# A change to a kernel

A Trainium2 kernel in raw Bass. Each change is traced through the code before it is run; then its result is given, and at the end why.

## The inputs

From the reference program:

~~~python
D_MODEL = 1024
BATCH = 1
SEQ = 256
DEPTH = 2
HEAD_DIM = 64
N_Q_HEADS = 8
N_KV_HEADS = 2
GQA_GROUP = N_Q_HEADS // N_KV_HEADS
ATTN_WIDTH = N_Q_HEADS * HEAD_DIM
KV_WIDTH = N_KV_HEADS * HEAD_DIM
WINDOW = 128
BLOCK = 128
CONV_WIDTH = D_MODEL - ATTN_WIDTH
CONV_KERNEL = 31
IN_PROJ_WIDTH = ATTN_WIDTH + 2 * KV_WIDTH + 2 * CONV_WIDTH
D_FF_DENSE = 2816
N_EXPERTS = 8
TOP_K = 2
D_FF_EXPERT = 3584
N_DENSE = (DEPTH + 1) // 2
N_MOE = DEPTH // 2
NORM_EPS = 1e-6
kernel_name = "hybrid_swa_sink_conformer_moe"
_drawn_inputs = setup_inputs
def setup_inputs(seed: int = 0) -> dict:
    key = jax.random.key(seed)
    ks = jax.random.split(key, 24)
    f32 = jnp.float32
    nrm = lambda k, shape, scale: jax.random.normal(k, shape, f32) * scale
    return {
        "x": nrm(ks[0], (BATCH, SEQ, D_MODEL), 1.0),
        "attn_norm_g": 1.0 + nrm(ks[1], (DEPTH, D_MODEL), 0.02),
        "w_in": nrm(ks[2], (DEPTH, D_MODEL, IN_PROJ_WIDTH), D_MODEL ** -0.5),
        "q_norm_g": 1.0 + nrm(ks[3], (DEPTH, HEAD_DIM), 0.02),
        "k_norm_g": 1.0 + nrm(ks[4], (DEPTH, HEAD_DIM), 0.02),
        "sinks": nrm(ks[5], (DEPTH, N_Q_HEADS), 0.5),
        "conv_w": nrm(ks[6], (DEPTH, CONV_KERNEL, CONV_WIDTH), CONV_KERNEL ** -0.5),
        "conv_b": nrm(ks[7], (DEPTH, CONV_WIDTH), 0.02),
        "conv_ln_g": 1.0 + nrm(ks[8], (DEPTH, CONV_WIDTH), 0.02),
        "conv_ln_b": nrm(ks[9], (DEPTH, CONV_WIDTH), 0.02),
        "w_out": nrm(ks[10], (DEPTH, D_MODEL, D_MODEL), D_MODEL ** -0.5),
        "ffn_norm_g": 1.0 + nrm(ks[11], (DEPTH, D_MODEL), 0.02),
        "dense_w_gate": nrm(ks[12], (N_DENSE, D_MODEL, D_FF_DENSE), D_MODEL ** -0.5),
        "dense_w_up": nrm(ks[13], (N_DENSE, D_MODEL, D_FF_DENSE), D_MODEL ** -0.5),
        "dense_w_down": nrm(ks[14], (N_DENSE, D_FF_DENSE, D_MODEL), D_FF_DENSE ** -0.5),
        "w_router": nrm(ks[15], (N_MOE, D_MODEL, N_EXPERTS), D_MODEL ** -0.5),
        "moe_w_gate": nrm(ks[16], (N_MOE, N_EXPERTS, D_MODEL, D_FF_EXPERT), D_MODEL ** -0.5),
        "moe_w_up": nrm(ks[17], (N_MOE, N_EXPERTS, D_MODEL, D_FF_EXPERT), D_MODEL ** -0.5),
        "moe_w_down": nrm(ks[18], (N_MOE, N_EXPERTS, D_FF_EXPERT, D_MODEL), D_FF_EXPERT ** -0.5),
    }
def setup_inputs(seed=0):
    import zlib
    import numpy as np
    out = dict(_drawn_inputs(seed))
    spreads = {}
    factors = {'q_norm_g': 3.058, 'k_norm_g': 5.324, 'sinks': 2.879}
    for name, (base, spread) in spreads.items():
        noise = np.random.default_rng([zlib.crc32(name.encode()), seed]).standard_normal(out[name].shape)
        drawn = base * np.exp(spread * noise) if base else spread * noise
        out[name] = __import__('jax').numpy.asarray(drawn.astype(out[name].dtype))
    for name, factor in factors.items():
        out[name] = (out[name] * factor).astype(out[name].dtype)
    return out
~~~

## The kernel

This version passes the check below. Parts that the changes do not touch are left out, as marked.

~~~python
from contextlib import ExitStack
import concourse.bass as bass
from concourse import mybir
F32 = mybir.dt.float32
F32R = mybir.dt.float32r
I32 = mybir.dt.int32
BF16 = mybir.dt.bfloat16
ALU = mybir.AluOpType
ACT = mybir.ActivationFunctionType
AX = mybir.AxisListType
P = 128
WINDOW = 128
# ... lines 13 to 15 left out
TERMS = ((0, 0), (0, 1), (1, 0))
def hybrid_trunk(nc, x, attn_norm_g, w_in, q_norm_g, k_norm_g, sinks, conv_w, conv_b, conv_ln_g,
                 conv_ln_b, w_out, ffn_norm_g, dense_w_gate, dense_w_up, dense_w_down,
                 w_router, moe_w_gate, moe_w_up, moe_w_down, out):
    _, S, D = x.shape
    L, _, IN_W = w_in.shape
    HD = q_norm_g.shape[1]
    NH = sinks.shape[1]
    TAPS, CW = conv_w.shape[1], conv_w.shape[2]
    AW = NH * HD
    KVW = (IN_W - AW - 2 * CW) // 2
    NKV = KVW // HD
    DFF = dense_w_gate.shape[2]
    NE, EFF = moe_w_gate.shape[1], moe_w_gate.shape[3]
    NB = S // P
    KC = D // P
# ... lines 32 to 47 left out
    assert NB == 2 and KC == 8 and CC == 4 and HD == 64 and NKV == 2 and NH == 8 and L == 2
# ... lines 49 to 59 left out
    with ExitStack() as ctx:
        def sb(name, shape, dt=F32):
            return ctx.enter_context(nc.sbuf_tensor(name, shape, dt))
        def sem(name):
            return ctx.enter_context(nc.semaphore(name))
# ... lines 65 to 68 left out
        hT_both = sb("hT_both", [P, 2 * KC * S], F32R)
        cat = [sb("cat_high", [P, KC, S], F32R), sb("cat_low", [P, KC, S], F32R)]
# ... lines 71 to 102 left out
        wr = sb("wr", [P, KC, QUAD])
        gcols = sb("gcols", [P, 2 * L * KC])
# ... lines 105 to 141 left out
        ps = ctx.enter_context(nc.psum_tensor("ps", [P, 8, 512], F32))
# ... lines 143 to 148 left out
        GAIN = (0, L * KC, KC, L * KC + KC)
# ... lines 150 to 157 left out
        ln_sq = h_flat[:, 0:CC * S].rearrange("p (c t) -> p c t", c=CC)
        ln_sd = h_flat[:, D:D + S]
        ln_r = h_flat[:, D + S:D + 2 * S]
        ln_total = [gnorm[:, 0, n * S:(n + 1) * S] for n in range(2)]
        ln_pairs = gnorm[:, 0, 2 * S:4 * S].rearrange("p (c t) -> p c t", c=2)
        k_sq = work_a[:, 0:NB * KVW].rearrange("p (b n) -> p b n", b=NB)
        kdup = work_a[:, 512:1024].rearrange("p (b g r d) -> p b g r d", b=NB, g=NKV, r=2)
        kT = work_a[:, 1024:1536].rearrange("p (g t) -> p g t", g=NKV)
        qT = work_a[:, 2048:3072].rearrange("p (j t) -> p j t", j=HP)
        hT_pair = hT_both[:, :].rearrange("p (k n t) -> p k n t", k=KC, n=2)
        hT = [hT_pair[:, :, n, :] for n in range(2)]
        act_part = [act_both[:, n * 1024:(n + 1) * 1024].rearrange("p (u f) -> p u f", u=2) for n in range(2)]
        hrep = [t[:, 0:4 * SPAN].bitcast(F32).rearrange("p (g s) -> p g s", g=4) for t in (act_both, hT_both)]
        tap_rows = work_b[:, 0:L * P].rearrange("n (l m) -> n l m", l=L)
        VEC = 3 * L * CC
        vec_rows = work_b[0:VEC + 2 * L, L * P:(L + 1) * P]
        gain_rows = work_b[0:2 * L * KC, 3 * P:4 * P]
        wconv = [t[:, b, :].rearrange("p (i g m) -> p i g m", i=TG, g=4) for t in (gnorm, h_td) for b in range(2)]
        pT = work_a[:, :].rearrange("p (m h q) -> p m h q", m=3, h=NH)
        sc1 = work_b[:, :].rearrange("p (h s) -> p h s", h=NH)
        scores = [sc0[:, :, :], sc1]
        onehot = work_b[:, 0:NB * NE * P].rearrange("p (b e c) -> p b e c", b=NB, e=NE)
        hT_plain = work_a[:, 0:KC * S].rearrange("p (k t) -> p k t", k=KC)
        lgT = work_a[:, 2048:2048 + S]
        xrows = sc0[:, :, :].rearrange("p h s -> p (h s)")[:, 0:D]
        fetched_rows = sc0[:, :, :].rearrange("p h s -> p (h s)")[:, 0:D + 8]
        row_rstd = sc0[:, :, :].rearrange("p h s -> p (h s)")[:, 0:S]
        diag = sc0[:, :, :].rearrange("p h s -> p (h s)")[:, S:2 * S].rearrange("p (b t) -> p b t", b=NB)
        y_sb = work_a[:, 0:D]
        silu_t = work_a[:, 2048:2560]
        prod_t = work_a[:, 2560:3072]
        xg = [t.rearrange("p k (r c) -> p k r c", r=2) for t in hT]
        y_part = [hT_both[:, n * D:(n + 1) * D] for n in range(2)]
        x_loaded = [sem("x_loaded0"), sem("x_loaded1")]
        half_projected = sem("half_projected")
        gain_ready = sem("gain_ready")
        second_half_low = sem("second_half_low")
        diag_done = sem("diag_done")
        rstd_spread = sem("rstd_spread")
        rstd_copied = sem("rstd_copied")
        val_scaled = sem("val_scaled")
        gate_scaled = sem("gate_scaled")
        dense_scaled = sem("dense_scaled")
        gate_taken = sem("gate_taken")
        up_taken = sem("up_taken")
        ident_ready = sem("ident_ready")
        gain_spread = sem("gain_spread")
        part_landed = [sem(f"part_landed{n}") for n in range(2)]
        half_high_done = sem("half_high_done")
        half_low_done = sem("half_low_done")
        consts_loaded = sem("consts_loaded")
        taps_loaded = sem("taps_loaded")
        sinks_loaded = sem("sinks_loaded")
        gain_rows_loaded = sem("gain_rows_loaded")
        gain_loaded = sem("gain_loaded")
        landed = [sem(f"landed{i}") for i in range(RAW_RING)]
        slot_claimed = sem("slot_claimed")
        w_high_done = sem("w_high_done")
        w_low_done = sem("w_low_done")
        w_used = sem("w_used")
        pool_consts = sem("pool_consts")
        dve_consts = sem("dve_consts")
        prm_turned = sem("prm_turned")
        prm_ready = sem("prm_ready")
        sq_done = sem("sq_done")
        rms_done = sem("rms_done")
        rstd_done = sem("rstd_done")
        h_done = sem("h_done")
        h_turned = sem("h_turned")
        hT_high_done = sem("hT_high_done")
        hT_low_done = sem("hT_low_done")
        sig_done = sem("sig_done")
        glu_done = sem("glu_done")
        first_replicated = sem("first_replicated")
        second_replicated = [sem(f"second_replicated{n}") for n in range(3)]
        SECOND = ((0, 6), (6, 11), (11, 16))
        wconv_built = sem("wconv_built")
        conv_done = sem("conv_done")
        conv_copied = sem("conv_copied")
        qk_sq_done = sem("qk_sq_done")
        v_done = sem("v_done")
        qk_ss_done = sem("qk_ss_done")
        qk_rms_done = sem("qk_rms_done")
        qk_step = sem("qk_step")
        qk_turned = sem("qk_turned")
        qkT_done = sem("qkT_done")
        scored = sem("scored")
        biased = sem("biased")
# ... lines 246 to 351 left out
        def shifted_copy(half, j, g):
            start = 2 * half * PITCH + j
            return (hrep[half][QUAD * j:QUAD * (j + 1), g, :],
# ... lines 355 to 357 left out
        def _(sp):
# ... lines 359 to 364 left out
            def front(l):
                b = S_FRONT[l]
                def channels(half, m):
                    col = (VAL, GATE)[m] + half * CW // 2
                    load(b + CHANNEL_SLOT[half, m], w_in_v[l, :, :, col:col + CW // 2], 8)
# ... lines 370 to 393 left out
            def replicate_second(l):
# ... lines 395 to 397 left out
                for n, (first, end) in enumerate(SECOND):
                    sp.wait_ge(second_replicated[n], 16 * (end - first) * (l + 1))
# ... lines 400 to 402 left out
            def dense_down(s, row):
                load(s, dd_v[:, row:row + 2, :], 2)
            def gate_up(s, e, g, i, per, half=(0, 1)):
                for n in half:
# ... lines 407 to 412 left out
            def expert_steps(s, experts, following, i, per):
                groups = [(e, g) for e in experts for g in range(EG)]
                for n, (e, g) in enumerate(groups):
# ... lines 416 to 421 left out
            def constants():
                for r, v in enumerate((conv_b, conv_ln_g, conv_ln_b)):
                    sp.dma_start(vec_rows[L * CC * r:L * CC * (r + 1), :], v.rearrange("l (c p) -> (l c) p", p=P)).then_inc(consts_loaded, 16)
                for r in range(2):
                    for n, g in enumerate((q_norm_g, k_norm_g)):
                        sp.dma_start(vec_rows[VEC + n * L:VEC + (n + 1) * L, r * HD:(r + 1) * HD], g).then_inc(consts_loaded, 16)
# ... lines 428 to 435 left out
            for f in range(DG - 1):
                dense_gate_up(S_DENSE + 2 + 3 * f, 256 * (f + 1))
                dense_down(S_DENSE + 4 + 3 * f, 2 * f)
            dense_down(S_DENSE + 3 * DG - 1, 2 * (DG - 1))
# ... lines 440 to 448 left out
            for n, (hf, t) in enumerate(((0, 0), (0, 1), (1, 0), (1, 1))):
                sp.wait_ge(combined, 5 + n)
                sp.dma_start(out_v[:, t, hf * 512:(hf + 1) * 512], xr[:, t, hf * 512:(hf + 1) * 512]).then_inc(out_stored, 16)
            sp.wait_ge(out_stored, 16 * 2 * NB)
        @block.gpsimd
        def _(pool):
# ... lines 455 to 485 left out
            def conv(l):
                pool.wait_ge(sq_done, 8 * l + 2)
                pool.wait_ge(hT_low_done, 2 * KC * l + KC)
# ... lines 489 to 556 left out
            def pick(rows, t):
# ... lines 558 to 561 left out
                link(pool.tensor_copy(rows[:, :, :], row_f[:, :, :]))
# ... lines 563 to 567 left out
            pool.tensor_tensor(wr[:, :, 0:NE], wr[:, :, 0:NE], gcols[:, GAIN[3]:GAIN[3] + KC].unsqueeze(2).to_broadcast([P, KC, NE]), ALU.mult).then_inc(router_scaled, 1)
# ... lines 569 to 599 left out
            def fetch_rows(rows, done, fetched):
                for n, (b, r) in enumerate(ROWS):
                    if done + n:
                        pool.wait_ge(combined, done + n)
                    pool.indirect_dma_start(out=xrows[:, :], out_offset=None, in_=y_dram[:, :],
                                            in_offset=bass.IndirectOffsetOnAxis(ap=rows[:, r, b:b + 1], axis=0)).then_inc(fetched, 16)
# ... lines 606 to 616 left out
        def _(act):
            def high(s, i=None, per=0):
                act.wait_ge(landed[s % RAW_RING], at(i, per // RAW_RING * 16, 16 * (s // RAW_RING + 1)))
                if s >= PART_RING:
                    act.wait_ge(w_used, at(i, per, s - PART_RING + 1))
                act.activation(w_part[0][:, s % PART_RING, :], raw[:, s % RAW_RING, :], ACT.Copy).then_inc(w_high_done, 1)
            def turned_high(q, ks):
                for k in ks:
                    act.wait_ge(h_turned, KC // 2 * q + turned_bank(k) + 1)
                    if k % 4 > 1:
                        act.wait_ge(hT_low_done, KC * q + k - 1)
                    act.activation(hT[0][:, k, :], turned(k), ACT.Copy,
                                   scale=gcols[:, GAIN[q] + k:GAIN[q] + k + 1]).then_inc(hT_high_done, 1)
            def opening():
                def high_part(s, n):
                    part = slice(n * SLOT // 4, (n + 1) * SLOT // 4)
# ... lines 633 to 656 left out
            def norm(q, slots, split=True):
# ... lines 658 to 662 left out
                if split:
                    turned_high(q, range(KC // 2))
                if not split:
                    for j in range(2):
                        act.wait_ge(h_turned, KC // 2 * q + j + 1)
# ... lines 668 to 672 left out
                if not split:
                    act.wait_ge(routed, 1)
                    act.activation(lgT, ps[:, 4, 0:S], ACT.Copy).then_inc(lgT_ready, 1)
                    act.wait_ge(h_turned, KC // 2 * q + 3)
# ... lines 677 to 679 left out
                if split:
                    turned_high(q, range(KC // 2, KC))
# ... lines 682 to 685 left out
                for slot in slots:
                    high(slot)
# ... lines 688 to 697 left out
            def front(l):
# ... lines 699 to 707 left out
                def gate(half):
                    act.wait_ge(gate_scaled, 2 * l + half + 1)
                    act.activation(sig[half], sig[half], ACT.Sigmoid).then_inc(sig_done, 1)
# ... lines 711 to 715 left out
                act.wait_ge(w_used, b + Q_SLOT + 2)
# ... lines 717 to 720 left out
                act.wait_ge(w_used, b + KV_SLOT + 1)
# ... lines 722 to 727 left out
                act.activation(qkr[:, :], qkss[:, :], ACT.Sqrt, scale=1.0 / HD, bias=eps_t[:, :]).then_inc(qk_rms_done, 1)
# ... lines 729 to 783 left out
            def act_copy(n, k, i, per_n):
                act.wait_ge(act_turned, at(i, per_n, n + k + 1))
                act.activation(act_part[0][:, k % 2, :], ps[:, 2, :], ACT.Copy).then_inc(act_high_done, 1)
            def expert_steps(s, n, e, experts, following, i, pers):
                per_s, per_n, per_e = pers
                for k in range(experts * EG):
# ... lines 790 to 793 left out
                    first = i is None and k == 0
                    if not first and (not last or i is not None):
                        act_copy(n, k, i, per_n)
                    if not last:
                        high(t + 3, i, per_s)
                        if first:
                            act_copy(n, k, i, per_n)
                        act.wait_ge(w_used, at(i, per_s, t + 2))
# ... lines 802 to 813 left out
                    if i is None and last:
                        for hf in range(2):
                            act.wait_ge(y_half, hf + 1)
                            act.activation(y_part[0][:, hf * 512:(hf + 1) * 512], ps[:, 4 + hf, :], ACT.Copy).then_inc(y_high_done, 1)
                    elif k % EG == EG - 1:
                        x_ = e + k // EG
                        act.wait_ge(w_used, at(i, per_s, t + (2 if last else 6)))
                        act.wait_ge(y_free, at(i, per_e, x_ + 1))
                        act.activation(y_sb, ps[:, 4:6, :].rearrange("p a n -> p (a n)"), ACT.Copy).then_inc(y_copied, 1)
            for n, g in enumerate((attn_norm_g, ffn_norm_g)):
                act.dma_start(gain_rows[n * L * KC:(n + 1) * L * KC, :], g.rearrange("l (k p) -> (l k) p", p=P)).then_inc(gain_rows_loaded, 16)
# ... lines 825 to 837 left out
            act.activation(act_part[0][:, 0, :], prod_t, ACT.Copy).then_inc(act_high_done, 1)
            high(b + 4)
            for f in range(DG - 1):
# ... lines 841 to 847 left out
                act.activation(act_part[0][:, 1 - u, :], prod_t, ACT.Copy).then_inc(act_high_done, 1)
# ... lines 849 to 855 left out
            for n, k in enumerate(BY_BANK):
                act.wait_ge(first_gathered, n // 2 + 1)
                act.activation(xg[0][:, k, 0, :], first_rows(k), ACT.Copy, scale=gcols[:, GAIN[3] + k:GAIN[3] + k + 1]).then_inc(first_high_done, 1)
            act.wait_ge(first_high_done, KC)
# ... lines 860 to 864 left out
            act.wait_ge(w_used, S_MOE + 2)
# ... lines 866 to 869 left out
            def one_pass(e, m):
# ... lines 871 to 874 left out
                act.wait_ge(w_used, at(m, OVER, S_OVER + 2))
# ... lines 876 to 881 left out
        def _(dve):
# ... lines 883 to 891 left out
            def low_half(s, n):
                dve.wait_ge(w_high_done, s + 1)
                part = slice(n * SLOT // 2, (n + 1) * SLOT // 2)
                dve.tensor_tensor(w_part[1][:, s % PART_RING, part], raw[:, s % RAW_RING, part], w_part[0][:, s % PART_RING, part],
                                  ALU.subtract).then_inc((second_half_low, w_low_done)[n], 1)
            def turned_low(q, ks):
                for k in ks:
                    dve.wait_ge(hT_high_done, KC * q + k + 1)
                    dve.scalar_tensor_tensor(out=hT[1][:, k, :], in0=turned(k), scalar=gcols[:, GAIN[q] + k:GAIN[q] + k + 1],
                                             in1=hT[0][:, k, :], op0=ALU.mult, op1=ALU.subtract).then_inc(hT_low_done, 1)
# ... lines 902 to 913 left out
            HALVES = [(b, slice(h * D // 2, (h + 1) * D // 2)) for b in range(NB) for h in range(2)]
            def add_rows(q, n):
                b, cols = HALVES[n]
                if n < 3:
                    dve.wait_ge(half_projected, 3 * (q - 1) + n + 1)
                else:
                    dve.wait_ge(w_used, (S_DENSE, S_FRONT[1], S_MOE)[q - 1])
                y = ps[:, 4 + 2 * b:6 + 2 * b, :].rearrange("p a n -> p (a n)")[:, cols]
                if q == 2:
                    dve.scalar_tensor_tensor(out=xr[:, b, cols], in0=y, scalar=rstd[:, 1, b:b + 1], in1=xr[:, b, cols],
                                             op0=ALU.mult, op1=ALU.add).then_inc(x_added, 1)
                else:
                    dve.tensor_tensor(xr[:, b, cols], xr[:, b, cols], y, ALU.add).then_inc(x_added, 1)
            def opening():
                dve.wait_ge(gain_spread, 1)
                dve.tensor_copy(gcols[:, :], ps[:, 6, 0:2 * L * KC]).then_inc(gain_ready, 1)
                def low_part(s, n):
                    part = slice(n * SLOT // 4, (n + 1) * SLOT // 4)
# ... lines 932 to 945 left out
            def norm(q, s):
# ... lines 947 to 950 left out
                turned_low(q, range(2, KC))
# ... lines 952 to 955 left out
            def norm_for_routing():
# ... lines 957 to 960 left out
                dve.wait_ge(h_turned, KC // 2 * 3 + 4)
# ... lines 962 to 969 left out
            def scale_rows(n):
                for b, cols in HALVES[n:n + 1]:
                    dve.scalar_tensor_tensor(out=h_td[:, b, cols], in0=xr[:, b, cols], scalar=rstd[:, 3, b:b + 1],
                                             in1=gnorm[:, 1, cols], op0=ALU.mult, op1=ALU.mult).then_inc(h_done, 1)
# ... lines 974 to 993 left out
            def front(l):
# ... lines 995 to 1000 left out
                def scale_val(half):
                    dve.wait_ge(w_used, b + CHANNEL_SLOT[half, 0] + 1)
                    dve.wait_ge(rstd_copied, 2 * l + 1)
                    by_row_rstd(hpad[:, 2 * half:2 * half + 2, PAD:PAD + S], ps[:, 4 + half, :].rearrange("p (c t) -> p c t", c=2)).then_inc(val_scaled, 1)
                def scale_gate(half):
                    dve.wait_ge(w_used, b + CHANNEL_SLOT[half, 1] + 1)
                    by_row_rstd(sig[half], ps[:, 6 + half, :].rearrange("p (c t) -> p c t", c=2)).then_inc(gate_scaled, 1)
                def glu(half):
                    dve.wait_ge(val_scaled, 2 * l + half + 1)
                    dve.wait_ge(sig_done, 2 * l + half + 1)
                    dve.tensor_tensor(hpad[:, 2 * half:2 * half + 2, PAD:PAD + S], hpad[:, 2 * half:2 * half + 2, PAD:PAD + S],
                                      sig[half], ALU.mult).then_inc(glu_done, 1)
# ... lines 1013 to 1016 left out
                if l == 0:
# ... lines 1018 to 1020 left out
                    dve.tensor_scalar(qkg[:, 0, :], ps[:, 3, L * P + VEC:L * P + VEC + L], HD ** -0.5, None, ALU.mult).then_inc(prm_ready, 1)
# ... lines 1022 to 1028 left out
                dve.tensor_reduce(qkss_b[:, :, 0:NH], q_sq.rearrange("p b (h d) -> p b h d", d=HD), AX.X, ALU.add).then_inc(qk_ss_done, 1)
                low(b + 7)
                dve.wait_ge(qk_sq_done, 4 * l + 4)
                dve.tensor_reduce(qkss_b[:, :, NH:], k_sq.rearrange("p b (h d) -> p b h d", d=HD), AX.X, ALU.add).then_inc(qk_ss_done, 1)
# ... lines 1033 to 1035 left out
                kr = qkr_b[:, :, NH:].unsqueeze(3).to_broadcast([P, NB, NKV, HD])
                k_ps = ps[:, 2, :].rearrange("p (b m d) -> p b m d", b=NB, d=HD)[:, :, 0:NKV, :]
                for r in range(2):
                    dve.tensor_tensor(kdup[:, :, :, r, :], k_ps, kr, ALU.mult).then_inc(qk_ready, 1)
                dve.tensor_tensor(q_n.rearrange("p b (h d) -> p b h d", d=HD), ps[:, 0:2, :].rearrange("p b (h d) -> p b h d", d=HD),
                                  qkr_b[:, :, 0:NH].unsqueeze(3).to_broadcast([P, NB, NH, HD]), ALU.mult).then_inc(qk_ready, 1)
# ... lines 1042 to 1108 left out
            def first_low():
                for n, k in enumerate(BY_BANK):
# ... lines 1111 to 1113 left out
                dve.wait_ge(first_low_done, KC)
# ... lines 1115 to 1135 left out
            def y_low(hf):
                dve.wait_ge(y_high_done, hf + 1)
                dve.tensor_tensor(y_part[1][:, hf * 512:(hf + 1) * 512], ps[:, 4 + hf, :],
                                  y_part[0][:, hf * 512:(hf + 1) * 512], ALU.subtract).then_inc(y_low_done, 1)
            def add_scattered(hf, b):
                dve.wait_ge(scattered, 2 * hf + b + 1)
                dve.scalar_tensor_tensor(out=xr[:, b, hf * 512:(hf + 1) * 512], in0=ps[:, 2 * hf + b, :], scalar=last_w[:, b:b + 1],
                                         in1=xr[:, b, hf * 512:(hf + 1) * 512], op0=ALU.mult, op1=ALU.add).then_inc(combined, 1)
            def act_low(n, k, i, per_n):
                dve.wait_ge(act_high_done, at(i, per_n, DG + n + k + 1))
                dve.tensor_tensor(act_part[1][:, k % 2, :], ps[:, 2, :], act_part[0][:, k % 2, :], ALU.subtract).then_inc(act_low_done, 1)
            def expert_steps(s, n, e, experts, following, i, pers):
                per_s, per_n, per_e = pers
                for k in range(experts * EG):
# ... lines 1150 to 1153 left out
                    first = i is None and k == 0
                    if first:
# ... lines 1156 to 1169 left out
                    if not first:
# ... lines 1171 to 1175 left out
                    dve.wait_ge(w_used, at(i, per_s, t + 4))
# ... lines 1177 to 1204 left out
            dve.wait_ge(w_used, b + 1)
# ... lines 1206 to 1208 left out
            dve.wait_ge(w_used, b + 2)
# ... lines 1210 to 1212 left out
            dve.tensor_tensor(act_part[1][:, 0, :], prod_t, act_part[0][:, 0, :], ALU.subtract).then_inc(act_low_done, 1)
            low(b + 4)
            for f in range(DG - 1):
                u = f % 2
                t = b + 2 + 3 * f
                dve.wait_ge(w_used, t + 1)
                dve.wait_ge(act_low_done, f + 1)
                both_parts(silu_t, 0).then_inc(gate_taken, 1)
                dve.wait_ge(gate_taken, f + 1)
                by_row_rstd(silu_t.rearrange("p (f t) -> p f t", f=2), silu_t.rearrange("p (f t) -> p f t", f=2)).then_inc(dense_scaled, 1)
                low(t + 3)
                dve.wait_ge(w_used, t + 2)
                both_parts(prod_t, 2).then_inc(up_taken, 1)
                dve.wait_ge(up_taken, f + 1)
# ... lines 1227 to 1230 left out
                dve.tensor_tensor(act_part[1][:, 1 - u, :], prod_t, act_part[0][:, 1 - u, :], ALU.subtract).then_inc(act_low_done, 1)
# ... lines 1232 to 1234 left out
            low(S_MOE)
            norm_for_routing()
            route()
            low(S_MOE + 2)
            first_low()
            low(S_MOE + 3)
            low(S_MOE + 4)
            low(S_MOE + 5)
            dve.wait_ge(w_used, S_MOE + 4)
            dve.wait_ge(silu_done, DG + 1)
            dve.tensor_tensor(prod_t, ps[:, 1, :], silu_t, ALU.mult).then_inc(prod_done, 1)
            n_passes = expert_steps(S_MOE + 4, 0, 0, NE, False, None, (0, 0, 0))
            def one_pass(e, m):
                dve.tensor_scalar(pos[:, :, :], possel[:, :, :], -float(P), None, ALU.add).then_inc(shifted, 1)
                dve.wait_ge(shifted, m + 1)
                for b in range(NB):
                    dve.tensor_tensor(onehot[:, b], iota_c[:, :].unsqueeze(1).to_broadcast([P, NE, P]),
                                      pos[:, b, :].unsqueeze(2).to_broadcast([P, NE, P]), ALU.is_equal).then_inc(onehot_done, 1)
                for j in range(3):
                    low(S_OVER + j, m, OVER)
                gather_low(m, 1, NE)
                low(S_OVER + 3, m, OVER)
                low(S_OVER + 4, m, OVER)
                dve.wait_ge(w_used, at(m, OVER, S_OVER + 4))
                dve.wait_ge(silu_done, at(m, EG, DG + NE * EG + 1))
                dve.tensor_tensor(prod_t, ps[:, 1, :], silu_t, ALU.mult).then_inc(prod_done, 1)
                low(S_OVER + 5, m, OVER)
                expert_steps(S_OVER + 4, NE * EG, NE, 1, False, m, (OVER, EG, 1))
            def late_rows():
                for n in range(2 * NB):
                    combine(n, late_fetched)
            overflow_passes(dve, n_passes, one_pass, late_rows)
        @block.tensor
        def _(pe):
            def mm(out_, lhsT, rhs, start, stop=False):
                return pe.matmul(out_, lhsT, rhs, start=start, stop=stop, skip_group_check=True)
            def terms(out_, tokens, tidx, weights, widx, start, stop, weights_move=True):
                for n, (a, w) in enumerate(TERMS):
                    x_ = tokens[a][tidx]
                    w_ = weights[w][widx]
# ... lines 1275 to 1280 stand in the diff
            def order(j):
                if j == 3:
                    return [(t, k, hf) for t in range(NB) for hf in range(2) for k in range(2)]
                return [(t, k, hf) for k in range(2) for t in range(NB) for hf in range(2)]
            def turn(b, ks):
                for j in ks:
                    for bank in range(2):
                        for k in (4 * j + bank, 4 * j + bank + 2):
                            last = pe.transpose(turned(k)[:, b * P:(b + 1) * P], xr[:, b, k * P:(k + 1) * P], ident[:, :])
                        if b == NB - 1:
                            last.then_inc(h_turned, 1)
            def turn_early(q):
                for n in range(3):
                    pe.wait_ge(x_added, 4 * (q - 1) + n + 1)
                    turn(n // 2, (n % 2,))
            def turn_rest(q):
                pe.wait_ge(x_added, 4 * (q - 1) + 4)
                turn(1, (1,))
            def spread_rstd(q):
                pe.wait_ge(diag_done, NB * (q + 1))
                for b in range(NB):
                    last = mm(ps[:, 7 if q == 1 else 2, b * P:(b + 1) * P], ones[:, :], diag[:, b, :], True, True)
                last.then_inc(rstd_spread, 1)
            def first_slots(q, s, outs):
                for m in range(2):
                    w = [part_slot(n, s + m, 8) for n in range(2)]
                    for ks in (range(KC // 2), range(KC // 2, KC)):
                        if ks.start and (q or m):
                            pe.wait_ge(w_low_done, s + m + 1)
                        elif m == 1 and q:
                            pe.wait_ge(second_half_low, q + 1)
                        elif q:
                            pe.wait_ge(w_low_done, s + 1)
                        for k in ks:
                            if q and m == 0 and k == 2:
                                turn_rest(q)
                            if m == 0:
                                pe.wait_ge(hT_low_done, KC * q + k + 1)
                            if q == 0 and m == 0 and k in (0, 2, 4):
                                pe.wait_ge(half_low_done, k // 2 + 1)
# ... lines 1321 to 1326 left out
                            for c in range(2):
                                last = terms(outs[m][:, c * S:(c + 1) * S], hT, (slice(None), k, slice(None)), w, (slice(None), k, slice(c * P, (c + 1) * P)),
                                             k == 0 and c == 0, k == KC - 1, weights_move=False)
                        if q and m == 1 and not ks.start:
                            spread_rstd(q)
                    last.then_inc(w_used, 1)
            def front(l):
                b = S_FRONT[l]
                def columns(half, m, c, ks):
                    w = slot(b + CHANNEL_SLOT[half, m], 8)
                    o = ps[:, 4 + 2 * m + half, c * S:(c + 1) * S]
                    for k in ks:
                        last = terms(o, hT, (slice(None), k, slice(None)), w, (slice(None), k, slice(c * P, (c + 1) * P)),
                                     k == 0 and c == 0, k == KC - 1, weights_move=False)
                    return last
                first_slots(2 * l, b, [ps[:, 4 + 2 * m, :] for m in range(2)])
                columns(1, 0, 0, range(KC))
                if l == 0:
                    spread_rstd(0)
                columns(1, 0, 1, range(KC)).then_inc(w_used, 1)
# ... lines 1347 to 1352 left out
                for j in range(2):
                    w = slot(b + Q_SLOT + j, 4)
                    for k in range(4):
                        for t in range(NB):
                            last = terms(ps[:, t, :], hT, (slice(None), 4 * j + k, slice(t * P, (t + 1) * P)), w, (slice(None), k, slice(None)),
                                         j == 0 and k == 0, j == 1 and k == 3)
                    last.then_inc(w_used, 1)
                w = slot(b + KV_SLOT, 8)
                for k in range(8):
                    for t in range(NB):
                        last = terms(ps[:, 2, t * 2 * KVW:(t + 1) * 2 * KVW], hT, (slice(None), k, slice(t * P, (t + 1) * P)), w, (slice(None), k, slice(None)),
                                     k == 0 and t == 0, k == 7)
                last.then_inc(w_used, 1)
                columns(1, 1, 0, range(KC))
                columns(1, 1, 1, range(KC // 2))
# ... lines 1368 to 1379 left out
                columns(1, 1, 1, range(KC // 2, KC)).then_inc(w_used, 1)
                pe.wait_ge(qkT_done, 2 * l + 2)
                pe.wait_ge(v_done, NB * (l + 1))
                for t in range(NB):
# ... lines 1384 to 1387 left out
                    for h in range(NH):
                        r, m = h % 2, head_place(h)
                        o = ps[:, T1_BANK[m // per_bank] if t else 2 + m // per_bank, (m % per_bank) * n:(m % per_bank + 1) * n]
                        last = mm(o, qT[r * HD:(r + 1) * HD, h // 2, t * P:(t + 1) * P], kT[r * HD:(r + 1) * HD, h // (NH // NKV), 0:n], True, True)
                    last.then_inc(scored, 1)
                def conv_chunk(c):
                    if c == 0:
                        pe.wait_ge(first_replicated, 16 * 16 * (l + 1))
                    if c == 2:
                        for n, (first, end) in enumerate(SECOND):
                            pe.wait_ge(second_replicated[n], 16 * (end - first) * (l + 1))
                    pe.wait_ge(wconv_built, CC * l + c + 1)
                    for i in range(TG):
                        for g in range(4):
                            last = mm(ps[QUAD * g:QUAD * (g + 1), CONV_BANK + c // 2, c % 2 * S:(c % 2 + 1) * S], wconv[c][:, i, g, :],
# ... lines 1403 to 1410 left out
                def attend(t):
                    pe.wait_ge(pT_done, 3 * l + (1, 3)[t])
                    for g in range(NKV):
                        for r in range(2):
                            h0 = g * (NH // NKV) + r
                            o = ps[r * HD:(r + 1) * HD, 0, 2 * g * P:(2 * g + 2) * P]
                            for kb in range(t + 1):
                                last = mm(o, v_sb[:, kb, g * HD:(g + 1) * HD], pT[:, t + kb, h0:h0 + 3:2, :], kb == 0, kb == t)
                    last.then_inc(pv_done, 1)
                conv_chunk(0)
                conv_chunk(1)
                conv_chunk(2)
                turn_probs(0)
                conv_chunk(3)
                attend(0)
                turn_probs(1)
                turn_probs(2)
                pe.wait_ge(ln_added, 2 * l + 1)
                mm(ps[:, 1, 0:S], mean_w[:, :], ln_total[0], True, True).then_inc(ln_sum, 1)
                def project(j, blocks=range(NB)):
                    w = slot(b + OUT_SLOT + j, 2)
                    for t, k, hf in order(j):
                        if t not in blocks:
                            continue
                        if j == 3 and (t, k, hf) == (1, 0, 1):
                            turn_early(2 * l + 1)
                        last = terms(ps[:, 4 + 2 * t + hf, :], cat, (slice(None), 2 * j + k, slice(t * P, (t + 1) * P)), w, (slice(None), k, slice(hf * 512, (hf + 1) * 512)),
                                     j == 0 and k == 0, j == 3 and k == 1)
                        if j == 3 and k == 1 and (t, hf) != (1, 1):
                            last.then_inc(half_projected, 1)
                    if NB - 1 in blocks:
                        last.then_inc(w_used, 1)
                pe.wait_ge(conv_copied, CC * (l + 1))
                pe.wait_ge(cat_low_done, 4 * l + 1)
                project(0, (0,))
                attend(1)
                pe.wait_ge(ln_added, 2 * l + 2)
                mm(ps[:, 1, S:2 * S], mean_w[:, :], ln_total[1], True, True).then_inc(ln_sum, 1)
                project(1, (0,))
                pe.wait_ge(cat_low_done, 4 * l + 2)
                project(0, (1,))
                project(1, (1,))
                pe.wait_ge(cat_low_done, 4 * l + 3)
                project(2)
                pe.wait_ge(cat_low_done, 4 * l + 4)
                project(3)
            def dense_gate_up(s, n):
                for m in range(2):
# ... lines 1459 to 1470 stand in the diff
                a = [t[:, u, :].rearrange("p (f t) -> p f t", f=2) for t in act_part]
                for t, f, hf in order(3 if stop else 0):
                    if stop and (t, f, hf) == (1, 0, 1):
                        turn_early(2)
                    last = terms(ps[:, 4 + 2 * t + hf, :], a, (slice(None), f, slice(t * P, (t + 1) * P)), w, (slice(None), f, slice(hf * 512, (hf + 1) * 512)),
                                 start and f == 0, stop and f == 1)
                    if stop and f == 1 and (t, hf) != (1, 1):
                        last.then_inc(half_projected, 1)
                last.then_inc(w_used, 1)
            def gather_first(b, ns):
                pe.wait_ge(onehot_done, b + 1)
                for n in ns:
                    for k in (4 * (n // 2) + n % 2, 4 * (n // 2) + n % 2 + 2):
                        last = mm(first_rows(k), xr[:, b, k * P:(k + 1) * P], onehot[:, b, 0, :], k % 4 < 2 and b == 0, b == 1)
                    if b == NB - 1:
                        last.then_inc(first_gathered, 1)
            def gather(i, per, e, e_reg):
                for j in range(2):
                    for k in range(4):
                        for b in range(NB):
                            last = mm(ps[:, (3, 6)[j], k * P:(k + 1) * P], h_td[:, b, (4 * j + k) * P:(4 * j + k + 1) * P],
                                      onehot[:, b, e_reg, :], k == 0 and b == 0, b == 1)
                    last.then_inc(gathered, 1)
            def turn_rows(i, per, e):
                pe.wait_ge(rows_scaled, at(i, per, e))
                for j in range(2):
                    for k in range(4):
                        last = pe.transpose(ps[:, (3, 6)[j], k * P:(k + 1) * P], xrows[:, (4 * j + k) * P:(4 * j + k + 1) * P], ident[:, :])
                    last.then_inc(gathered, 1)
            def arriving_rows(j, w):
                for a, ns in ((0, range(2)), (1, range(1))):
                    for m in range(4):
                        k = BY_BANK[4 * j + m] - 4 * j
                        pe.wait_ge((first_high_done, first_low_done)[a], 4 * j + m + 1)
                        for n in ns:
                            last = mm(ps[:, 0, :], xg[a][:, 4 * j + k, 0, :], w[n][:, k, :], (a, j, m, n) == (0, 0, 0, 0), (a, j, m) == (1, 1, 3))
                return last
            def gate_up(s, r, i, per, arriving=False, ms=range(2)):
                for m in ms:
                    for j in range(2):
                        w = slot(s + 2 * m + j, 4, i, per)
                        if arriving and m == 0:
                            last = arriving_rows(j, w)
                            last.then_inc(w_used, 1)
                            continue
                        for k in range(4):
                            last = terms(ps[:, m, :], xg, (slice(None), 4 * j + k, r, slice(None)), w, (slice(None), k, slice(None)),
                                         j == 0 and k == 0, j == 1 and k == 3)
                        last.then_inc(w_used, 1)
# ... lines 1520 to 1523 left out
            def down_and_scatter(t, a):
                def scatter(hf, b, part):
                    return mm(ps[:, 2 * hf + b, :], slot_of[:, b, :], y_part[part][:, hf * 512:(hf + 1) * 512], part == 0, part == 1)
                pe.wait_ge(slot_copied, 1)
                for j in range(2):
                    w = slot(t + j, 2)
                    for hf in range(2):
                        for f in range(2):
                            last = terms(ps[:, 4 + hf, :], a, (slice(None), 2 * j + f, slice(None)), w, (slice(None), f, slice(hf * 512, (hf + 1) * 512)),
# ... lines 1533 to 1548 left out
                pe.sem_inc(w_used, 2)
                pe.sem_inc(y_copied, 1)
                return n_passes
            def expert_steps(s, n, e, experts, following, i, pers):
                per_s, per_n, per_e = pers
                for k in range(experts * EG):
# ... lines 1555 to 1573 left out
                    a = [p_[:, k % 2, :].rearrange("p (f c) -> p f c", f=4) for p_ in act_part]
                    if last_step and i is None:
                        return down_and_scatter(t, a)
                    mid = i is None and k == experts * EG - 2
                    for j in range(2):
                        w = slot(t + (0 if last_step else 4) + j, 2, i, per_s)
                        if j == 1 and mid:
                            pe.wait_ge(prod_done, at(i, per_n, DG + n + k + 2))
                            turn_act()
                        for f in range(2):
                            for hf in range(2):
                                last = terms(ps[:, 4 + hf, :], a, (slice(None), 2 * j + f, slice(None)), w, (slice(None), f, slice(hf * 512, (hf + 1) * 512)),
                                             k % EG == 0 and j == 0 and f == 0, k % EG == EG - 1 and j == 1 and f == 1)
                        last.then_inc(w_used, 1)
                    if not last_step and not mid:
                        pe.wait_ge(prod_done, at(i, per_n, DG + n + k + 2))
                        turn_act()
            def idle(n):
                for _ in range(n):
                    mm(ps[:, 7, 0:2 * P], ones[:, :], ones[:, :].unsqueeze(1).to_broadcast([P, 2, P]), True, True)
            pe.wait_ge(dve_consts, 3)
            idle(4)
            pe.wait_ge(ident_ready, 2)
            pe.wait_ge(dve_consts, DVE_CONSTS)
            def turn_half(j, banks):
                pe.wait_ge(x_loaded[j], 16)
                for bank in banks:
                    for b in range(NB):
                        for k in (4 * j + bank, 4 * j + bank + 2):
                            last = pe.transpose(turned(k)[:, b * P:(b + 1) * P], xr[:, b, k * P:(k + 1) * P], ident[:, :])
                    last.then_inc(h_turned, 1)
            turn_half(0, (0,))
            pe.wait_ge(gain_rows_loaded, 32)
            pe.transpose(ps[:, 6, 0:2 * L * KC], gain_rows, ident[0:2 * L * KC, 0:2 * L * KC]).then_inc(gain_spread, 1)
            turn_half(0, (1,))
            turn_half(1, range(2))
            front(0)
            b = S_DENSE
            first_slots(1, b, [ps[:, 4 + m, :] for m in range(2)])
            for f in range(DG - 1):
                dense_gate_up(b + 2 + 3 * f, f)
                pe.wait_ge(act_low_done, f + 1)
                if f == 0:
                    pe.wait_ge(rstd_copied, 2)
                    for bank in range(4, 8):
                        mm(ps[:, bank, 0:P], zero_r[:, :], zero_r[:, :], True)
                dense_down(b + 4 + 3 * f, f % 2, False, False)
            pe.wait_ge(act_low_done, DG)
            dense_down(S_FRONT[1] - 1, 0, False, True)
            front(1)
            def fill(n, bank):
                for _ in range(n):
                    mm(ps[:, bank, :], zero_r[:, :], w_part[0][:, S_MOE % PART_RING, 0:512], True, True)
            def router(i, rows):
                for g in range(4):
                    last = mm(ps[QUAD * g:QUAD * (g + 1), 4, 0:rows], wr[:, 4 * i + g, :], hT_plain[:, 4 * i + g, 0:rows], i == 0, i == 1)
                return last
            pe.wait_ge(router_scaled, 1)
            pe.wait_ge(w_low_done, S_MOE + 1)
            pe.wait_ge(hT_plain_done, 2)
            router(0, S)
            pe.wait_ge(hT_plain_done, 4)
            router(1, P).then_inc(routed, 1)
            turn_rest(3)
            pe.wait_ge(lgT_ready, 1)
            mm(ps[:, 0, 0:NE], lgT[:, 0:P], mask[:, 0:NE], True, True).then_inc(summed, 1)
            mm(ps[:, 5, 0:NE], lgT[:, P:S], mask[:, 0:NE], True)
            pe.wait_ge(hT_plain_done, 6)
            for k in range(4, KC):
                last = mm(ps[:, 5, 0:NE], hT_plain[:, k, P:S], wr[:, k, 0:NE], False, k == KC - 1)
            last.then_inc(summed, 1)
            fill(3, 7)
            pe.wait_ge(pool_consts, 12)
            pe.wait_ge(rank_tiles, 1)
            pe.wait_ge(sel_done, 1)
            mm(ps[:, 4, 0:NE], tri[:, :], sel[:, 0, :], True, True).then_inc(counted, 1)
            fill(3, 7)
            gather_first(0, range(2))
            pe.wait_ge(sel_done, 2)
            mm(ps[:, 7, 0:NE], tri[:, :], sel[:, 1, :], True)
            mm(ps[:, 7, 0:NE], ones_b[:, :], sel[:, 0, :], False, True)
            mm(ps[:, 7, NE:2 * NE], ones_b[:, :], sel[:, 0, :], False)
            mm(ps[:, 7, NE:2 * NE], ones_b[:, :], sel[:, 1, :], False, True).then_inc(counted, 1)
            gather_first(0, range(2, 4))
            gather_first(1, range(4))
            pe.sem_inc(gathered, 2)
            gate_up(S_MOE, 0, None, 0, arriving=True)
            pe.wait_ge(silu_done, DG + 1)
            gate_up(S_MOE + 4, 0, None, 0, ms=(0,))
            pe.wait_ge(prod_done, DG + 1)
            turn_act()
# ... lines 1665 to 1694 left out
~~~

## The check

Each version is built for the chip and then run in the instruction-level simulator with its race detector on. The run must end, and the outputs must be finite and agree with the reference within bounds. A version can fail by a data race, a semaphore race, a deadlock, NaN or inf, wrong values, a read of memory that it has not written, or a refusal by the build. The simulator fills memory that was never written with NaN and refuses most reads of bytes that still belong to an earlier tile.

## Change 1, to the kernel above

~~~diff
--- before.py
+++ after.py
@@ -1275,6 +1275,13 @@
                     lhsT, rhs = (x_, w_) if weights_move else (w_, x_)
                     last = mm(out_, lhsT, rhs, start and n == 0, stop and n == 2)
                 return last
+            def row_halves(outs, tokens, tidxs, weights, widxs, start, stop):
+                half = [slice(h * HD, (h + 1) * HD) for h in range(2)]
+                for n, (a, w) in enumerate(TERMS):
+                    for o, h in ((0, 0), (1, 1), (0, 1), (1, 0)):
+                        last = mm(outs[o], tokens[a][tidxs[o]][half[h]], weights[w][widxs[o]][half[h]],
+                                  start and n == 0 and o == h, stop and n == 2 and o != h)
+                return last
             def slot(s, k, i=None, per=0):
                 pe.wait_ge(w_low_done, at(i, per, s + 1))
                 return [part_slot(0, s, k), part_slot(1, s, k)]
@@ -1459,12 +1466,13 @@
                     w = slot(s + m, 8)
                     if n:
                         pe.wait_ge((gate_taken, up_taken)[m], n)
-                    for f in range(2):
-                        cols = slice(f * P, (f + 1) * P)
+                    for n in range(2):
                         for k in range(KC):
-                            mm(ps[:, 2 * m + f, :], w[0][:, k, cols], hT_pair[:, k, :, :], k == 0)
-                        for k in range(KC):
-                            last = mm(ps[:, 2 * m + f, 0:S], w[1][:, k, cols], hT[0][:, k, :], False, k == KC - 1)
+                            for f, h in ((0, 0), (1, 1), (0, 1), (1, 0)):
+                                rows = slice(h * HD, (h + 1) * HD)
+                                o = ps[:, 2 * m + f, 0:S] if n else ps[:, 2 * m + f, :]
+                                last = mm(o, w[n][rows, k, f * P:(f + 1) * P], hT[0][rows, k, :] if n else hT_pair[rows, k, :, :],
+                                          n == 0 and k == 0 and f == h, n == 1 and k == KC - 1 and f != h)
                     last.then_inc(w_used, 1)
             def dense_down(s, u, start, stop):
                 w = slot(s, 2)
~~~

### Trace

1. Hunks in order.
 - Hunk 1 adds a helper `row_halves` to the tensor block. It slices partitions in two halves of `HD` = 64 and issues four matmuls per entry of `TERMS`. It names no bank or semaphore itself.
 - Hunk 2 rewrites the body of `dense_gate_up(s, n)`. Banks `2 * m + f` (0, 1 for m=0; 2, 3 for m=1), weights `w[0]`/`w[1]`, and `hT_pair`/`hT[0]` are now read in 64-partition halves. The loop variable that selects the weight part is called `n`. The wait on `(gate_taken, up_taken)[m]` and the increment of `w_used` stay in the text.

2. Hunk 1: is `row_halves` called? The diff adds no call, and none appears in the printed code. `HD`, `TERMS` and `mm` exist in the enclosing scopes. A function never called emits no instruction, so this hunk changes nothing in the program that is built.

3. Hunk 2, arithmetic. For one m the old code ran, per f, eight 512-column matmuls with `w[0]` against both token parts, then eight 256-column ones with `w[1]` against `hT[0]`.
 - The new code runs n=0 over k=0..7 and then n=1 over k=0..7, each with pairs (0,0), (1,1), (0,1), (1,0) of (f,h).
 - Every (f, k, h) occurs once per n, and the two 64-row halves add up to the 128-row contraction. The sum is the same in exact arithmetic.

4. Hunk 2, flags. The start flag is `n == 0 and k == 0 and f == h`.
 - At k=0, (0,0) starts bank 2m and (1,1) starts bank 2m+1. Both come first on their banks and write all 512 columns. (0,1) and (1,0) then accumulate with start false.
 - Stop falls at n=1, k=7 on (0,1) and (1,0), the last matmul on each bank. The Trainium skill's PSUM page says a matmul without `first_mm` adds where the bit is set, and the bits of 512 columns on all partitions are set by the starting matmul. The accumulation closes.

5. Hunk 2, operands. `w[n][rows, k, f * P:(f + 1) * P]` is 64 partitions × 128 columns. `hT_pair[rows, k, :, :]` is 64 × 512, and `hT[0][rows, k, :]` is 64 × 256. Starts are 0 or 64, and both operands of one matmul start on the same partition. The moving size stays at 512 and the output at one bank. The shapes fit.

6. Could two row tiles meet in one bank? The Trainium skill's PSUM page says different row tiles may not access one bank at the same time. The order puts h=0 on bank 2m beside h=1 on bank 2m+1, then swaps.
 - (0,1) uses the row tile that (1,1) occupies, and (1,1) was issued after (0,0). TensorE matmuls start and finish in program order, so (0,0) with its equal length is over when (1,1) is.
 - Where lengths change, from 512 to 256 at n=1, the first (0,0) uses row tile 0, held by the preceding (1,0), which was issued after (0,1) on that bank.
 - Whether the checker wants more than this queue order is not settled by a printed line. It remains a possible concern, not a certain fault.

7. Hunk 2, the name `n`. `n` is the parameter of `dense_gate_up(s, n)`, passed as f by `dense_gate_up(b + 2 + 3 * f, f)`. The outer loop is `for m in range(2):`, and the wait `if n: pe.wait_ge((gate_taken, up_taken)[m], n)` is inside it. The new `for n in range(2):` rebinds that same local and leaves it at 1. The m=1 trip therefore tests n=1 whatever f was.

8. First call, f=0, s = b+2, with b = `S_DENSE`.
 - m=0: `n` is 0, so no wait is emitted. Slot b+2 is consumed, and `last.then_inc(w_used, 1)` raises `w_used` from b+2 (after `first_slots`) to b+3. `n` is now 1.
 - m=1: `if n:` is true, so `pe.wait_ge(up_taken, 1)` is emitted ahead of the matmuls of slot b+3. The earlier version emitted no wait here.

9. Who makes `up_taken` reach 1? The printed increment is the DVE's `both_parts(prod_t, 2).then_inc(up_taken, 1)` in its f loop.
 - At f=0, t = b+2. Ahead of it in the same DVE stream stands `dve.wait_ge(w_used, t + 2)`, that is b+4.
 - `w_used` reaches b+4 only when PE finishes slot b+3, the m=1 trip that is waiting. PE holds for `up_taken` ≥ 1 and DVE holds for `w_used` ≥ b+4. The cycle is closed.

10. Could an omitted earlier DVE line (1206 to 1212) raise `up_taken` first? The printed `dve.wait_ge(up_taken, f + 1)`, placed right after the increment to guard the read of `prod_t`, counts the f=0 increment as number one. The unmodified PE wait at value f likewise asks for f increments before step f overwrites. An earlier increment would leave both one short, so the count fits a zero start. The only `pe.sem_inc(w_used, 2)` shown is in the expert path, later on the blocked PE queue.

11. Remaining trips. For f=5, m=0 would wait `gate_taken` ≥ 5 correctly, but m=1 would wait only `up_taken` ≥ 1 instead of 5. For f = DG−2 it is the same. None of these trips is reached, because PE stops in the call with f=0.

12. Ranking. The hang at the first `dense_gate_up` holds on every schedule, since the wait sits in PE's own in-order stream and its only provider depends on the work behind it. The weak waits of step 11 lie beyond it, and the row-tile question of step 6 is only possible. The expected result is a deadlock in layer 0's dense feed-forward, with PE on `up_taken` and DVE on `w_used`.

Verdict before the run: it deadlocks (chance of passing: 2 in 100).

### Result

The version failed with a data race.

~~~text
PsumBankConflict: PSUM bank conflict (core 0): PE WRITE(ps) and the earlier PE WRITE(ps) both use PSUM bank 0, partitions 0-31, and nothing orders them: the earlier instruction is PE instruction #719 and engine PE is only synchronized with PE instructions through #632. PSUM collision: two Tensor Engine matmuls from different row tiles (stationary operands at SBUF partitions 0 and 64, tiling mode 64x128) write the same PSUM bank quadrant (partitions 0-127 and 0-127) without ordering. The PE array runs different row tiles of one tiling mode concurrently; on trn2 this is NRT error 1004 (PSUM_COLLISION) at 4 or more fp32 columns per matmul and silently wrong sums at 1-2 columns.
Prior Instruction I-6597 :  PE Matmult wait:S[w_low_done]>=14 out=[dt.float32@ps_set:[[4096, 128], [1, 512]]] in=[dt.float32r@hT_both_set:[[4096, 64], [1, 512]], dt.float32r@w_high_set+2048:[[6144, 64], [1, 128]]] start_tensor_calc=True stop_tensor_calc=False tile_size=(64, 128) tile_position=(0, 0) 
Current Instruction I-6599 :  PE Matmult out=[dt.float32@ps_set:[[4096, 128], [1, 512]]] in=[dt.float32r@hT_both_set+262144:[[4096, 64], [1, 512]], dt.float32r@w_high_set+395264:[[6144, 64], [1, 128]]] start_tensor_calc=False stop_tensor_calc=False tile_size=(64, 128) tile_position=(64, 0) 
~~~

## Trying a fix

The message names the first and third matmuls of the m=0 trip: `(0, 0)` writes bank 0 from partitions 0 to 63, and `(0, 1)` writes it from partition 64. PE's known synchronization stops at #632, before #719, and queue order does not order different row tiles of one tiling mode on one PSUM bank quadrant. The tuple `for f, h in ((0, 0), (1, 1), (0, 1), (1, 0))` swaps tiles at every `k`. Step 6 left this open. A repair needs a wait or an explicit drain at each swap. Finishing all parts and `k` before swapping needs one wait per trip; separate banks would alter the layout that `both_parts` reads. Uncalled `row_halves` has the same slip, so it now issues one phase. Steps 7 to 9 also hold: `for n in range(2)` overwrites the parameter, so the hidden deadlock is mended by renaming.

~~~diff
--- before.py
+++ after.py
@@ -201,4 +201,5 @@
         gate_taken = sem("gate_taken")
         up_taken = sem("up_taken")
+        halves_done = sem("halves_done")
         ident_ready = sem("ident_ready")
         gain_spread = sem("gain_spread")
@@ -1276,10 +1277,11 @@
                     last = mm(out_, lhsT, rhs, start and n == 0, stop and n == 2)
                 return last
-            def row_halves(outs, tokens, tidxs, weights, widxs, start, stop):
+            def row_halves(outs, tokens, tidxs, weights, widxs, start, stop, swap):
                 half = [slice(h * HD, (h + 1) * HD) for h in range(2)]
                 for n, (a, w) in enumerate(TERMS):
-                    for o, h in ((0, 0), (1, 1), (0, 1), (1, 0)):
+                    for o in range(2):
+                        h = o ^ swap
                         last = mm(outs[o], tokens[a][tidxs[o]][half[h]], weights[w][widxs[o]][half[h]],
-                                  start and n == 0 and o == h, stop and n == 2 and o != h)
+                                  start and n == 0, stop and n == 2)
                 return last
             def slot(s, k, i=None, per=0):
@@ -1467,11 +1469,16 @@
                     if n:
                         pe.wait_ge((gate_taken, up_taken)[m], n)
-                    for n in range(2):
-                        for k in range(KC):
-                            for f, h in ((0, 0), (1, 1), (0, 1), (1, 0)):
-                                rows = slice(h * HD, (h + 1) * HD)
-                                o = ps[:, 2 * m + f, 0:S] if n else ps[:, 2 * m + f, :]
-                                last = mm(o, w[n][rows, k, f * P:(f + 1) * P], hT[0][rows, k, :] if n else hT_pair[rows, k, :, :],
-                                          n == 0 and k == 0 and f == h, n == 1 and k == KC - 1 and f != h)
+                    for swap in range(2):
+                        if swap:
+                            last.then_inc(halves_done, 1)
+                            pe.wait_ge(halves_done, 2 * n + m + 1)
+                        for part in range(2):
+                            for k in range(KC):
+                                for f in range(2):
+                                    h = f ^ swap
+                                    rows = slice(h * HD, (h + 1) * HD)
+                                    o = ps[:, 2 * m + f, 0:S] if part else ps[:, 2 * m + f, :]
+                                    last = mm(o, w[part][rows, k, f * P:(f + 1) * P], hT[0][rows, k, :] if part else hT_pair[rows, k, :, :],
+                                              swap == 0 and part == 0 and k == 0, swap == 1 and part == 1 and k == KC - 1)
                     last.then_inc(w_used, 1)
             def dense_down(s, u, start, stop):
~~~

Within each phase a bank sees one row tile, and the wait orders the swap. Between calls, `w_used` followed by `gate_taken` or `up_taken` orders reuse of the banks, now with the right `n`. Each m trip adds one to `halves_done`, so `2 * n + m + 1` fits. Starts and stops still fall first and last on each bank. Remaining risks are the extra semaphore, whose total is not printed, and a later conflict that this stop hid. Chance of passing: 84 in 100.

The patched version passed the check.

The run confirms that the patched program passes; it was not run on a chip. The patch cures both faults: the wait on `halves_done` orders each swap, and `part` leaves `n` alone. No run tested the renaming alone. The two phases of a trip can no longer overlap. `row_halves` now issues one phase per call and leaves the wait between phases to its caller; it stays uncalled, so no run tested it. The claim about the layout that `both_parts` reads guesses at left-out lines.

## Why change 1 failed

The deciding rule is in the message and in the Trainium skill's PSUM page: software must synchronize row tiles that write one bank. Before the change, `dense_gate_up` used all 128 rows, so its matmuls had one row tile.

A chip is at risk: the page measured error 1004 for two such writes at 4 or more columns, and these have 512. This exact order, with (1,1) between, was not run on a chip.

The trace in hindsight. Step 6 went wrong. It found the right pair, quoted the right rule, then argued against the conflict with "(0,0) with its equal length is over when (1,1) is". That infers synchronization from queue order and from equal lengths. The PSUM page leaves the ordering of row tiles to software, and the printed loop has no `wait_ge` between (0,0) and (0,1). Its conclusion that the conflict was only a possible concern was therefore also wrong.

Steps 7 to 9 describe a real second fault, which no run reached. It lies at m=1, while the conflict is at the third matmul of m=0, so step 12's ranking was wrong too.

To carry over. When a change lets matmuls from different row tiles of one tiling mode write the same PSUM bank and partition quadrant, as splitting a contraction into partition halves does, look for a wait or an explicit drain that orders the two writes; TensorE program order does not count as one.
